# A change to a kernel

A Trainium2 kernel in raw Bass. Each change is traced through the code before it is run; then its result is given, and at the end why.

## The inputs

From the reference program:

~~~python
D_MODEL = 1024
BATCH = 1
SEQ = 1024
DEPTH = 1
DEC_BATCH = 8
DEC_SEQ = 4
PAST_LEN = 1024
PAGE_SIZE = 128
HEAD_DIM = 64
A_HEADS = 8
A_KV_HEADS = 2
A_GROUP = A_HEADS // A_KV_HEADS
IDX_HEADS = 8
IDX_DIM = 64
TOPK_MAX = 256
B_HEADS = 4
N_GROUPS = 3
DILATED_GROUPS = ((128, 1), (512, 4), (2048, 16))
MEM_TOKENS = 256
MEM_HEADS = 4
D_FF = ((8 * D_MODEL // 3 + 255) // 256) * 256
ROPE_THETA = 10000.0
RMS_EPS = 1e-6
BLOCK_Q = 128
A_Q = A_HEADS * HEAD_DIM
A_KV = A_KV_HEADS * HEAD_DIM
IDX_Q = IDX_HEADS * IDX_DIM
B_W = B_HEADS * HEAD_DIM
MEM_W = MEM_HEADS * HEAD_DIM
IN_SPLITS = (A_Q, A_KV, A_KV, IDX_Q, IDX_DIM, IDX_HEADS) + (B_W,) * (3 * N_GROUPS) + (D_MODEL, D_MODEL)
D_IN = sum(IN_SPLITS)
SPLIT_OFFSETS = tuple(int(c) for c in np.cumsum(IN_SPLITS)[:-1])
ATTN_SCALE = HEAD_DIM ** -0.5
IDX_SCALE = (IDX_HEADS * IDX_DIM) ** -0.5
kernel_name = "hybrid_dsa_dilated_gated_decoder_step"
~~~

The reference program's inputs, by name, type and shape:

~~~text
x_prompt: float32 [1, 1024, 1024]
x_sample: float32 [8, 4, 1024]
mem_prompt: float32 [1, 256, 1024]
cache_attn_kv: float32 [1, 80, 128, 2, 2, 64]
cache_idx_k: float32 [1, 80, 128, 64]
cache_win1_kv: float32 [1, 8, 128, 2, 4, 64]
cache_win2_kv: float32 [1, 8, 512, 2, 4, 64]
cache_win3_kv: float32 [1, 8, 1024, 2, 4, 64]
cache_mem_kv: float32 [1, 8, 256, 2, 4, 64]
page_table: int32 [8, 8]
g_mix: float32 [1, 1024]
w_in: float32 [1, 1024, 5704]
w_br_a: float32 [1, 512, 1024]
w_br_b: float32 [1, 256, 1024]
w_out: float32 [1, 1024, 1024]
g_mem: float32 [1, 1024]
w_mem_q: float32 [1, 1024, 256]
w_mem_kv: float32 [1, 1024, 512]
w_mem_o: float32 [1, 256, 1024]
g_ffn: float32 [1, 1024]
w_ffn_in: float32 [1, 1024, 5632]
w_ffn_out: float32 [1, 2816, 1024]
g_final: float32 [1024]
~~~

## The kernel

This version passes the check below. Parts that the changes do not touch are left out, as marked.

~~~python
import numpy as np
import concourse.bass as bass
from concourse import mybir
from contextlib import ExitStack
F32 = mybir.dt.float32
F32R = mybir.dt.float32r
I32 = mybir.dt.int32
ALU = mybir.AluOpType
ACT = mybir.ActivationFunctionType
AX = mybir.AxisListType.X
P = 128
D = 1024
KC = D // P
SEQ = 1024
NT = SEQ // P
# ... lines 16 to 23 left out
HD = 64
AH, AKV = 8, 2
# ... lines 26 to 31 left out
TOPK = 256
# ... lines 33 to 56 left out
SEL_TILES = list(range(TOPK // P, NT))
# ... lines 58 to 75 left out
SEL_OFF = {}
_o = 0
for _i in SEL_TILES:
    SEL_OFF[_i] = _o
    _o += (_i + 1) * P
SEL_OFF["s"] = _o
NKS = PAST + NS
SEL_COLS = _o + NKS
# ... lines 84 to 117 left out
def alloc(nc, ctx):
    def sb(name, shape, dt=F32):
        return ctx.enter_context(nc.sbuf_tensor(name, shape, dt))
# ... lines 121 to 123 left out
    def sem(name):
        handles.append(nc.alloc_semaphore(name))
        return handles[-1]
    ctx.callback(lambda: (nc.clear_and_free_semaphores(handles), nc.all_engine_barrier()))
    return sb, ps, sem
def project_and_select(nc, d, sel, spare):
    ctx = ExitStack()
    with ctx:
        sb, ps, sem = alloc(nc, ctx)
# ... lines 133 to 140 left out
        ident = sb("ident1", [P, P])
# ... lines 142 to 144 left out
        tri = spare
# ... lines 146 to 181 left out
        s_const = sem("s_const")
# ... lines 183 to 210 left out
        s_row = sem("s_row")
# ... lines 212 to 268 left out
        def rows(i):
# ... lines 270 to 318 left out
        with nc.Block() as block:
            @block.sync
            def _(sp):
# ... lines 322 to 378 left out
                sp.dma_start(rope[:, :, :], d["rope"].rearrange("(i p) c -> p i c", p=P)).then_inc(s_const, 16)
                sp.dma_start(tri[:, :], d["tri_idx"]).then_inc(s_const, 16)
                sp.dma_start(new_idx[:, :], d["new_idx"]).then_inc(s_const, 16)
                sp.dma_start(row_sel[:, :, :], d["row_sel"].rearrange("p (a c) -> p a c", a=2)).then_inc(s_const, 16)
# ... lines 383 to 396 left out
                for u in range(2):
                    sp.dma_start(w_rows[:, u:u + 1], zw[u].unsqueeze(1)).then_inc(s_row, 16)
                    sp.dma_start(qis_row[:, u, :], d["z_qi"].rearrange("(u b) (h e) -> u (b h) e", u=2, e=HD)[u]).then_inc(s_row, 16)
# ... lines 400 to 420 left out
            def _(act):
# ... lines 422 to 558 left out
                for s in range(FIRST_STEP[NIDX], len(STEPS)):
# ... lines 560 to 588 left out
                    if SUM_AT <= s < SUM_AT + 3:
# ... lines 590 to 592 left out
                        act.activation(sel[0:NS, o:o + THIRD], pt[0:NS, 1, 0:THIRD], ACT.Copy).then_inc(s_scs, 1)
# ... lines 594 to 610 left out
            def _(pool):
# ... lines 612 to 617 left out
                done = [0]
                def rotate(s):
# ... lines 620 to 635 left out
                    pool.wait_ge(s_pool, done[0])
# ... lines 637 to 644 left out
                pool.wait_ge(s_const, 16 * 4)
# ... lines 646 to 686 left out
            def _(dve):
# ... lines 688 to 741 left out
                def best(group, rnd):
                    arrays = [(NS, SEL_OFF["s"], NKS) if key == "s" else (P, SEL_OFF[key], (key + 1) * P) for key in group]
                    for u, (r, o, n) in enumerate(arrays):
                        if rnd:
                            dve.wait_ge(s_rep, taken[0] - len(group) + 1 + u)
                        dve.max(out=m8[0:r, u, :], in_=sel[0:r, o:o + n]).then_inc(s_max, 1)
# ... lines 748 to 756 left out
                dve.wait_ge(s_const, 16 * 4)
                for p in range(EARLY):
                    weigh(p)
                dve.wait_ge(s_row, 64)
# ... lines 761 to 813 left out
            def _(pe):
# ... lines 815 to 884 left out
                def turn_sample():
                    pe.wait_ge(s_row, 64)
# ... lines 887 to 997 left out
BR, OR = 16, 5
# ... lines 999 to 1015 left out
def attend_window(nc, d, km_t, vm):
    ctx = ExitStack()
    with ctx:
        sb, ps, sem = alloc(nc, ctx)
        ident = sb("ident2", [P, P])
# ... lines 1021 to 1027 left out
        p_t = ps("p_t", [P, 2, 512])
        p_o = ps("p_o", [P, 512])
# ... lines 1030 to 1052 left out
        s_exp = sem("w_exp")
# ... lines 1054 to 1056 left out
        s_pv = sem("w_pv")
# ... lines 1058 to 1069 left out
        with nc.Block() as block:
            @block.sync
            def _(sp):
                sp.dma_start(ident[:, :], d["ident"]).then_inc(s_ident, 16)
                for j in range(NB_J):
# ... lines 1075 to 1081 left out
                    if j >= BR:
                        sp.wait_ge(s_pv, j - BR + 2)
# ... lines 1084 to 1093 left out
            def _(act):
# ... lines 1095 to 1099 left out
                def exp(j):
                    act.wait_ge(s_sm, j + 1)
                    u, w = j % 3, width(j) // BH
                    for h in range(BH):
                        e = act.activation(probs[:, u, h * w:(h + 1) * w], probs[:, u, h * w:(h + 1) * w], ACT.Exp, scale=-1.0,
                                           bias=ob_row[:, j % OR, 256 + h:257 + h], accum_out=ob_row[:, j % OR, 260 + h:261 + h])
                    e.then_inc(s_exp, 1)
                def take_probs(j):
                    act.wait_ge(s_pt, j + 1)
                    if j >= 2:
                        act.wait_ge(s_pv, j - 1)
                    act.activation(probs_t[:, j % 2, 0:512], p_t[:, 0, 0:512], ACT.Copy).then_inc(s_ptA, 1)
# ... lines 1112 to 1119 left out
            def _(pool):
# ... lines 1121 to 1125 left out
                def store_block(j):
                    g, u = B_JOBS[j]
                    pool.wait_ge(s_oev, j + 1)
                    pool.wait_ge(s_exp, j + 1)
# ... lines 1130 to 1136 left out
            def _(dve):
# ... lines 1138 to 1153 left out
                def take_probs(j):
# ... lines 1155 to 1158 left out
                    if j >= 2:
                        dve.wait_ge(s_pv, j - 1)
                    dve.tensor_copy(probs_t[:, j % 2, 512:w], p_t[:, 1, 0:w - 512]).then_inc(s_ptD, 1)
                def take_block(j):
                    dve.wait_ge(s_pv, j + 1)
                    if j >= OR:
                        dve.wait_ge(s_ob[j % OR], stored_b[j - OR])
                    dve.tensor_copy(ob_row[:, j % OR, 0:256], p_o[:, 0:256]).then_inc(s_oev, 1)
                def take_side(j):
                    kind, a, b = SIDE[j]
                    dve.wait_ge(s_pv, j + 1)
# ... lines 1170 to 1188 left out
            def _(pe):
# ... lines 1190 to 1210 left out
                def turn_probs(j):
                    pe.wait_ge(s_exp, j + 1)
# ... lines 1213 to 1216 left out
                    for c in range(width(j) // P):
                        m = pe.transpose(p_t[:, c // 4, c % 4 * P:(c % 4 + 1) * P], probs[:, j % 3, c * P:(c + 1) * P], ident[:, :])
                    m.then_inc(s_pt, 1)
                def side(j):
# ... lines 1221 to 1223 left out
                    if kind == "m":
                        pe.wait_ge(s_min, 16)
                        for i in range(2):
                            pe.transpose(p_o[:, 256 + i * P:256 + (i + 1) * P], m_in[:, i, a * P:(a + 1) * P], ident[:, :])
# ... lines 1228 to 1232 left out
                    else:
                        for i in range(2):
                            pe.transpose(p_o[:, 256 + i * P:256 + (i + 1) * P], k_row[:, i, a * P:(a + 1) * P], ident[:, :])
                def values(j):
# ... lines 1237 to 1248 left out
                    for h in range(BH):
                        for n, v in enumerate(slots):
                            m = pe.matmul(p_o[:, h * HD:(h + 1) * HD], probs_t[:, j % 2, c * P:(c + 1) * P],
                                          b_row[:, v, 512 + h * HD:512 + (h + 1) * HD], start=(n == 0), stop=(n == len(slots) - 1))
                            c += 1
                    m.then_inc(s_pv, 1)
                pe.wait_ge(s_ident, 16)
                for it in range(LAST):
                    for j in turns[it]:
                        turn(j)
                    if it < NB_J:
                        logits(it)
                    if 0 <= it - 2 < NB_J:
# ... lines 1262 to 1290 stand in the diff
            AUX[a + min(b - a - 1, x * span // len(jobs))].append(job)
    for i in range(NT):
        done = UNITS_TO[i + 1] - 1 + (4 if i < NT - 1 else 2)
        AUX[done].append(("d", i, 0))
        AUX[done + 1].append(("e", i, 0))
        AUX[done + 2].append(("w", i, 0))
        AUX[done + 3].append(("f", i, 0))
        AUX[done + 4].append(("g", i, 0))
    return first
FIRST_AUX = fill_aux()
TURN_KINDS_A = ("tri", "q", "k", "b", "d", "w")
TURN_KINDS_D = ("q", "k", "n", "e")
TURN_ORDER = [t for jobs in [FIRST_AUX] + AUX for t in jobs if t[0] not in ("max", "f", "g")]
TURN_AT = {t: n for n, t in enumerate(TURN_ORDER)}
TAKEN_A = [sum(t[0] in TURN_KINDS_A for t in TURN_ORDER[:n + 1]) for n in range(len(TURN_ORDER))]
TAKEN_D = [sum(t[0] in TURN_KINDS_D for t in TURN_ORDER[:n + 1]) for n in range(len(TURN_ORDER))]
def attend_sparse(nc, d, sel, oa, kv_pages, early):
    ctx = ExitStack()
    with ctx:
        sb, ps, sem = alloc(nc, ctx)
        ident = sb("ident_a", [P, P])
        ident_r = sb("ident_ar", [P, P], F32R)
        cur = sb("cur_a", [P, P])
# ... lines 1314 to 1320 stand in the diff
        k_hi = sb("k_hi", [P, AKV, SEQ], F32R)
        k_lo = sb("k_lo", [P, AKV, SEQ], F32R)
        bias_t = sb("bias_t", [P, 2, NT, P], F32R)
        e_t = sb("e_t", [P, NE, 512])
        e_sum = sb("e_sum", [P, 2, AKV, 512])
        ones = sb("ones_a", [P, 32])
        unused = sb("unused_a", [P, 2, 512])
        nm_row = sb("nm_row", [P, 2, HD + AH])
        nm_two = sb("nm_two", [P, 2, AH])
        o_n = sb("o_n", [P, 512])
        den = sb("den_a", [P, AKV, P])
        rden = sb("rden_a", [P, AKV, 4])
# ... lines 1333 to 1335 left out
        p_o = ps("pa_o", [P, 2, 512])
        p_m = ps("pa_m", [P, 2, 512])
        p_t = ps("pa_t", [P, 2, 512])
        s_const = sem("a_const")
        s_set = sem("a_set")
        s_idr = sem("a_idr")
        s_first = sem("a_first")
        s_pages = sem("a_pages")
# ... lines 1344 to 1351 stand in the diff
        s_qm = sem("a_qm")
        s_mx = sem("a_mx")
        s_mxD = sem("a_mxD")
        s_nm = sem("a_nm")
        s_sc = sem("a_sc")
        s_exp = sem("a_exp")
        s_pv = sem("a_pv")
        s_sum = sem("a_sum")
        s_on = sem("a_on")
# ... lines 1361 to 1397 stand in the diff
                sp.dma_start(early["ident"][:, :], d["ident"]).then_inc(s_early, 16)
                sp.dma_start(early["hmask"][:, :], d["head_mask"]).then_inc(s_early, 16)
                sp.dma_start(early["row_exp"][:, :, :], d["row_exp"].rearrange("r (u c) -> r u c", u=2)).then_inc(s_early, 16)
                sp.dma_start(early["q_row"][:, :, :], d["z_qa"].rearrange("r c -> (r c)").rearrange("(u p e) -> p u e", u=2, e=HD)).then_inc(s_early, 16)
                sp.dma_start(early["k_new"][:, :], new[:, 512:640]).then_inc(s_early, 16)
                sp.wait_ge(s_set, 1)
# ... lines 1404 to 1407 left out
            def _(act):
                def take(t):
# ... lines 1410 to 1412 left out
                    n = TURN_AT[t]
                    act.wait_ge(s_turn, n + 1)
                    src = p_t[:, n % 2, :].rearrange("p (a c) -> p a c", c=P)
                    if kind == "tri":
                        out, src = tri_t[:, :], p_t[:, n % 2, 0:P]
                    elif kind == "q":
                        if i >= 3:
                            act.wait_ge(s_sc, UNITS_TO[i - 2])
# ... lines 1421 to 1424 left out
                    elif kind == "d":
                        if i:
                            act.wait_ge(s_turn, TURN_AT[("e", i - 1, 0)] + 1)
                        out, src = den[:, :, :], src[:, 0:AKV, :]
                    elif kind == "w":
                        if i:
# ... lines 1431 to 1439 stand in the diff
                    act.wait_ge(s_sc, k + 1)
                    if k >= NE:
                        act.wait_ge(s_pv, k - NE + 1)
                        act.wait_ge(s_sum, ADD_NO[k - NE] if k - NE in ADD_NO else ADD_NO[k - NE + 2])
                    act.activation(e_t[:, k % NE, :], p_s[:, k % 2, :], ACT.Exp, scale=ATT_SCALE).then_inc(s_exp, 1)
                def out_high(i):
                    act.wait_ge(s_on, i + 1)
                    src, x = out_rows(o_n[:, :], i)
                    act.activation(oa[0][:, :, x], src, ACT.Copy).then_inc(s_ohi, 1)
                act.wait_ge(s_const, 32)
# ... lines 1450 to 1452 left out
                for k in range(len(AUX)):
                    if k < NU:
# ... lines 1455 to 1461 left out
            def _(pool):
                def copy_hi(i, g):
                    pool.wait_ge(s_tA, TAKEN_A[TURN_AT[("q", i, g)]])
                    if i >= 3:
                        pool.wait_ge(s_sc, UNITS_TO[i - 2])
# ... lines 1467 to 1471 left out
                    pool.dma_start(dst[b, 0:keep, :], d["cache_win"][g][b, have - keep:have, :]).then_inc(s_win, 16)
                def add(k):
                    i, g, c = UNITS[k]
                    if k not in ADD_NO:
                        return
                    if c <= 1 and i >= 2:
# ... lines 1478 to 1486 stand in the diff
                pool.memset(ones[:, :], 1.0)
                pool.memset(early["v_new"][:, :], 0.0)
                pool.memset(nm_row[:, :, 0:HD], 0.0).then_inc(s_set, 1)
                pool.wait_ge(s_set, 1)
                for g in range(3):
                    keep = d["new_win_sample"][g].shape[1] - DS
                    new = d["z_b"][g][SEQ:T, :].rearrange("(b t) c -> b t c", t=DS)
                    pool.dma_start(d["new_win_sample"][g][:, keep:keep + DS, :], new[:, :, 256:768]).then_inc(s_win, 16)
                def queries(t):
# ... lines 1496 to 1501 left out
                for t in FIRST_AUX:
                    queries(t)
                for k in range(NU):
                    for t in AUX[k]:
                        queries(t)
                    if k >= 1:
                        add(k - 1)
                add(NU - 1)
                pool.wait_ge(s_win, 16 * 3 * (DB + 1))
            @block.vector
            def _(dve):
                def take(t):
                    kind, i, c = t
                    n = TURN_AT[t]
                    if kind not in TURN_KINDS_D:
                        return
                    dve.wait_ge(s_turn, n + 1)
                    src = p_t[:, n % 2, :].rearrange("p (a c) -> p a c", c=P)
                    if kind == "e":
                        dve.reciprocal(rden[:, :, :], src[:, 0:AKV, 0:P:32]).then_inc(s_tD, 1)
                        return
                    if kind == "n":
                        dve.tensor_tensor(q_m[HD:HD + AH, i % 3, :, :], p_t[HD:HD + AH, n % 2, 0:P].unsqueeze(1).broadcast_to([AH, AH, P]),
                                          ident[HD:HD + AH, HD:HD + AH].unsqueeze(2).broadcast_to([AH, AH, P]), ALU.mult).then_inc(s_tD, 1)
                        return
                    dve.wait_ge(s_tA, TAKEN_A[n])
                    if kind == "q":
                        lo = q_st[HD:P, i % 3, 4 * c:4 * c + 4, :]
                        dve.tensor_tensor(lo, src[HD:P, :, :], lo.bitcast(F32), ALU.subtract).then_inc(s_tD, 1)
                    else:
                        x = slice(i * P, (i + 1) * P)
                        dve.tensor_tensor(k_lo[0:HD, :, x], src[0:HD, 0:2, :], k_hi[0:HD, :, x].bitcast(F32), ALU.subtract).then_inc(s_tD, 1)
                def out_whole(i):
                    dve.wait_ge(s_tA, TAKEN_A[TURN_AT[("w", i, 0)]])
                    dve.wait_ge(s_pv, UNITS_TO[i + 1])
                    if i:
                        dve.wait_ge(s_olo, i)
                    dve.tensor_tensor(o_n[:, :], p_o[:, i % 2, :], wide[:, :], ALU.mult).then_inc(s_on, 1)
                def out_low(i):
                    dve.wait_ge(s_ohi, i + 1)
# ... lines 1542 to 1559 stand in the diff
                dve.wait_ge(s_const, 32)
                dve.tensor_copy(first[:, P:2 * P], cur[:, :]).then_inc(s_first, 1)
                dve.wait_ge(s_first, 1)
                for jobs in [FIRST_AUX] + AUX:
                    for t in jobs:
                        if t[0] == "max":
# ... lines 1566 to 1573 left out
            def _(pe):
                def turn(t):
                    kind, i, c = t
                    n = TURN_AT[t]
                    if n >= 2:
                        if TAKEN_A[n - 2]:
                            pe.wait_ge(s_tA, TAKEN_A[n - 2])
                        if TAKEN_D[n - 2]:
                            pe.wait_ge(s_tD, TAKEN_D[n - 2])
# ... lines 1583 to 1604 stand in the diff
                        for g in range(AKV):
                            m = pe.transpose(p_t[:, n % 2, g * P:(g + 1) * P], den[:, g, :], ident[:, :])
                    elif kind == "w":
                        pe.wait_ge(s_tD, TAKEN_D[TURN_AT[("e", i, 0)]])
                        for h in range(4):
                            for g in range(AKV):
# ... lines 1611 to 1633 stand in the diff
                            pe.wait_ge(s_mxD, x - 1)
                        pe.matmul(p_m[:, x % 2, 0:w], q_st[:, i % 3, h, :], k_hi[:, h // 4, 512 * c:512 * c + w], start=True, stop=True).then_inc(s_mx, 1)
                def scores(k):
                    i, g, c = UNITS[k]
                    if k == 0:
                        pe.wait_ge(s_idr, 1)
                        pe.wait_ge(s_first, 1)
                    if k == UNITS_TO[i]:
                        pe.wait_ge(s_tA, ready_A(i))
                        pe.wait_ge(s_tD, ready_D(i))
                        pe.wait_ge(s_qm, 2 * (i + 1))
                    if k >= 2:
                        pe.wait_ge(s_exp, k - 1)
                    out = p_s[:, k % 2, :]
                    x = slice(c * P, (c + 1) * P)
# ... lines 1649 to 1669 stand in the diff
                        maxes(t[1], t[2])
                    else:
                        turn(t)
                for k in range(len(AUX)):
                    if k < NU:
                        scores(k)
                    if k % 2 and 0 <= k - 3 < NU:
# ... lines 1677 to 1682 left out
def attend_sample_a(nc, d, sel, oa, ob, kv_pages, spare, early):
    ctx = ExitStack()
    with ctx:
        sb, ps, sem = alloc(nc, ctx)
        ident, hmask, row_exp, q_row, k_new, v_new, pages = (early[x] for x in ("ident", "hmask", "row_exp", "q_row", "k_new", "v_new", "pages"))
# ... lines 1688 to 1706 left out
        p_o = ps("p_o3", [P, 512])
        p_t = ps("p_t3", [P, 2, 512])
# ... lines 1709 to 1727 left out
        s_exp = sem("b_exp")
        s_pt = sem("b_pt")
        s_ptev = sem("b_ptev")
        s_pv = sem("b_pv")
# ... lines 1732 to 1744 left out
        with nc.Block() as block:
            @block.sync
            def _(sp):
                for half in range(2):
                    x = slice(HALF * half, HALF * (half + 1))
# ... lines 1750 to 1760 left out
                by_pair = o_row[:, :].rearrange("r (h g e) -> r h g e", h=4, g=AKV)
                for g in range(AKV):
                    sp.dma_start(by_pair[:, :, g, :], d["o_s"][:, 256 * g:256 * g + 256].rearrange("r (h e) -> r h e", h=4)).then_inc(s_orow, 16)
            @block.scalar
            def _(act):
                act.activation(ob[0][:, :, SEQ:T], spare[:, 0:2 * NS].rearrange("p (c r) -> p c r", c=2), ACT.Copy).then_inc(s_obs, 1)
# ... lines 1767 to 1769 left out
                def keys(b):
# ... lines 1771 to 1775 left out
                def rest_high(i):
                    act.wait_ge(s_ct, i + 1)
                    act.activation(ob[0][:, :, i * P:(i + 1) * P], p_t[:, i % 2, 0:256].rearrange("p (a c) -> p a c", a=2), ACT.Copy).then_inc(s_chi, 1)
                def weights(u):
                    act.wait_ge(s_sm, u + 1)
                    act.activation(probs[:, 0:NKS], probs[:, 0:NKS], ACT.Exp, scale=-1.0, bias=st[:, u, 0:1],
                                   accum_out=st[:, u, 1:2]).then_inc(s_exp, 1)
                    for c in range(3):
                        w = min(4, 9 - 4 * c)
                        act.wait_ge(s_pt, 3 * u + c + 1)
                        act.activation(probs_t[:, 4 * c:4 * c + w, :], p_t[:, c % 2, 0:w * P].rearrange("p (a c) -> p a c", c=P),
                                       ACT.Copy).then_inc(s_ptev, 1)
                def shares(half):
                    x = slice(HALF * half, HALF * (half + 1))
                    act.wait_ge(s_diff, half + 1)
                    act.activation(ex[:, :, x, :], ex[:, :, x, :], ACT.Exp).then_inc(s_ex, 1)
                for u in range(2):
                    for b in (range(6) if u == 0 else range(6, DB)):
                        keys(b)
# ... lines 1795 to 1802 left out
                act.activation(oa[0][:, :, SEQ:T], p_n[:, 0:4 * NS].rearrange("p (a c) -> p a c", a=4), ACT.Copy).then_inc(s_ohi, 1)
            @block.gpsimd
            def _(pool):
                pool.memset(probs[:, NKS:9 * P], 0.0).then_inc(s_pad, 1)
                x = slice(HALF, NT)
# ... lines 1808 to 1817 left out
            def _(dve):
# ... lines 1819 to 1823 left out
                for u in range(2):
                    for g in range(AKV):
                        q = dve.tensor_scalar(q_exp[:, u, g * HD:(g + 1) * HD], q_row[:, u, :], hmask[:, g:g + 1], None, ALU.mult)
                q.then_inc(s_qexp, 1)
                def shares(half):
                    x = slice(HALF * half, HALF * (half + 1))
# ... lines 1830 to 1853 left out
                def out(u):
                    dve.wait_ge(s_exp, u + 1)
                    chain(dve.reciprocal(st[:, u, 2:3], st[:, u, 1:2]))
                    chain(dve.tensor_scalar(st[:, u, 3:5], hmask[:, 0:2], st[:, u, 2:3], None, ALU.mult))
                    dve.wait_ge(s_pv, 4 * u + 4)
                    chain(dve.tensor_scalar(o_half[:, u, 0, :], p_o[:, 0:HD], st[:, u, 3:4], None, ALU.mult))
                    dve.scalar_tensor_tensor(out=o_half[:, u, 1, :], in0=p_o[:, HD:P], scalar=st[:, u, 4:5], in1=o_half[:, u, 0, :],
# ... lines 1861 to 1886 left out
            def _(pe):
# ... lines 1888 to 1912 left out
                def bias_and_new(u):
                    if u:
                        pe.wait_ge(s_sm, 1)
                    bias = sel[0:NS, SEL_OFF["s"]:SEL_OFF["s"] + NKS]
# ... lines 1917 to 1931 left out
                def values(u):
                    for c in range(3):
                        pe.wait_ge(s_exp, u + 1)
# ... lines 1935 to 1945 left out
                    for k in range(9):
                        for b in range(4):
# ... lines 1948 to 1950 left out
                            if k == 8:
                                m.then_inc(s_pv, 1)
# ... lines 1953 to 1975 left out
class InverseRoot:
    def __init__(self, name, sem, inv, p_sum, p_inv, ones, ident, st):
        self.inv, self.p_sum, self.p_inv, self.ones, self.ident, self.st = inv, p_sum, p_inv, ones, ident, st
        self.s_sum, self.s_mean, self.s_root, self.s_col, self.s_wide, self.s_inv = (sem(f"{name}_{x}") for x in ("sum", "mn", "root", "col", "wide", "inv"))
    def tensor_sum(self, pe, more=(), from_tile=TILES):
# ... lines 1981 to 1986 left out
        m.then_inc(self.s_sum, 1)
# ... lines 1988 to 1999 left out
    def vector_mean(self, dve):
        dve.wait_ge(self.s_sum, 1)
# ... lines 2002 to 2017 left out
def merge(nc, d, oa, ob, h_t, n, inv, w_first, gains):
    ctx = ExitStack()
    with ctx:
        sb, ps, sem = alloc(nc, ctx)
        ident = sb("ident6", [P, P])
# ... lines 2023 to 2032 left out
        s_const = sem("e_const")
# ... lines 2034 to 2055 left out
        with nc.Block() as block:
            @block.sync
            def _(sp):
# ... lines 2059 to 2084 left out
                sp.dma_start(ident[:, :], d["ident"]).then_inc(s_const, 16)
# ... lines 2086 to 2185 left out
            def _(pe):
                def turn_x(i):
                    r = NS if i == NT else P
                    if i == 0:
                        pe.wait_ge(s_const, 16)
# ... lines 2191 to 2197 left out
                for s, (m, t) in enumerate(steps):
# ... lines 2199 to 2209 left out
                    parts = [(oa, 0, 4, 0), (ob, 4, 6, 1)] if m < KC else [(n, 0, KC, 0)]
# ... lines 2211 to 2221 left out
def attend_mem(nc, d, km_t, vm, h_t, n, inv_in, inv_out, w_first, w_first_r, gains, kept):
    ctx = ExitStack()
    with ctx:
        sb, ps, sem = alloc(nc, ctx)
        ident = sb("ident7", [P, P])
        ones = sb("ones7", [P, 2])
# ... lines 2228 to 2249 left out
        p_t = ps("p_t7", [P, 2, 512])
        p_o = ps("p_o7", [P, 512])
        p_x = ps("p_x7", [P, 512])
        s_const = sem("f_const")
# ... lines 2254 to 2256 left out
        s_q = sem("f_q")
# ... lines 2258 to 2260 left out
        s_k = [sem(f"f_k{u}") for u in range(2)]
        s_v = sem("f_v")
# ... lines 2263 to 2279 left out
        s_nm = sem("f_nm")
        s_exp = sem("f_exp")
# ... lines 2282 to 2284 left out
        s_pv = sem("f_pv")
        s_rd = sem("f_rd")
        s_row = sem("f_row")
# ... lines 2288 to 2300 left out
        root = InverseRoot("f_n", sem, inv_in, p_x, [p_t[:, 0, :], p_t[:, 1, :]], ones, ident, sb("root7", [P, 3, TILES]))
# ... lines 2302 to 2310 left out
        with nc.Block() as block:
            @block.sync
            def _(sp):
                sp.dma_start(ident[:, :], d["ident"]).then_inc(s_const, 16)
                sp.dma_start(ones[:, :], d["ones"][:, 0:2]).then_inc(s_const, 16)
                for b in range(DB):
# ... lines 2317 to 2319 left out
                    sp.dma_start(k_in[:, b % 2, :, :], src[:, :, 0:256]).then_inc(s_k[b % 2], 16)
                    sp.dma_start(v_s[:, b, :, :], src[:, :, 256:512]).then_inc(s_v, 16)
# ... lines 2322 to 2330 left out
            def _(act):
                def split_hi(f):
                    u = f % 2
                    if f >= 2:
                        act.wait_ge(s_w[u], 16)
                        act.wait_ge(s_q, NQ)
# ... lines 2337 to 2349 left out
                for b in range(DB):
# ... lines 2351 to 2353 left out
                    act.activation(k_t[:, b % 2, :], p_t[:, b % 2, :], ACT.Copy).then_inc(s_ktev, 1)
# ... lines 2355 to 2357 left out
                act.activation(probs_s[:, :], p_x[:, 256:512], ACT.Exp, scale=ATT_SCALE, bias=st[:, 1:2], accum_out=st[:, 2:3]).then_inc(s_se, 1)
# ... lines 2359 to 2368 left out
                for it in range(LAST):
                    i = it - 2
                    if 0 <= i < NT:
                        act.wait_ge(s_pt, i + 1)
                        if i >= 2:
                            act.wait_ge(s_pv, i - 1)
                        act.activation(probs_t[:, i % 2, 0:512], p_t[:, 0, :], ACT.Copy).then_inc(s_ptA, 1)
                    i = it - 1
                    if 0 <= i < NT:
                        act.wait_ge(s_nm, i + 1)
# ... lines 2379 to 2383 left out
                        e.then_inc(s_exp, 1)
# ... lines 2385 to 2422 left out
            def _(dve):
# ... lines 2424 to 2435 left out
                def queries(s):
                    t, c = THIRDS[s // 2], s % 2
                    x = slice(t * THIRD, (t + 1) * THIRD)
                    dve.wait_ge(s_q, s + 1)
# ... lines 2440 to 2474 left out
                for it in range(LAST):
                    i = it - 3
                    if 0 <= i < NT:
                        dve.wait_ge(s_pv, i + 1)
# ... lines 2479 to 2482 left out
                        dve.tensor_tensor(om_row[:, i % 2, :].rearrange("p (h e) -> p h e", h=BH), p_o[:, 0:256].rearrange("p (h e) -> p h e", h=BH),
                                          den[:, i % 4, :].unsqueeze(2).broadcast_to([P, BH, HD]), ALU.mult).then_inc(s_row, 1)
                    i = it - 2
                    if 0 <= i < NT:
                        dve.wait_ge(s_pt, i + 1)
                        if i >= 2:
                            dve.wait_ge(s_pv, i - 1)
                        dve.tensor_copy(probs_t[:, i % 2, 512:1024], p_t[:, 1, :]).then_inc(s_ptD, 1)
                    i = it
                    if i < NT:
                        dve.wait_ge(s_qk, i + 1)
                        if i >= 2:
                            dve.wait_ge(s_exp, i - 1)
# ... lines 2496 to 2498 left out
                        dve.tensor_scalar(top[:, i % 2, :], rden[:, i % 2, :], -ATT_SCALE, None, ALU.mult).then_inc(s_nm, 1)
# ... lines 2500 to 2526 left out
            def _(pe):
                def turn_mem(b):
                    pe.wait_ge(s_k[b % 2], 16 * (b // 2 + 1))
# ... lines 2530 to 2556 left out
                def mem_values():
                    pe.wait_ge(s_sptev, 1)
                    pe.wait_ge(s_v, 16 * DB)
# ... lines 2560 to 2565 left out
                for s in range(NQ):
# ... lines 2567 to 2569 left out
                    for k in range(KC):
# ... lines 2571 to 2578 left out
                        if k == KC - 1:
                            m.then_inc(s_q, 1)
# ... lines 2581 to 2590 left out
                    if s == 0:
                        pe.wait_ge(s_const, 32)
# ... lines 2593 to 2732 left out
def feed_forward(nc, d, h_t, n, n_raw, inv, w_first, w_first_r, gains, products):
    ctx = ExitStack()
    with ctx:
        sb, ps, sem = alloc(nc, ctx)
        ident = sb("ident8", [P, P])
        ones = sb("ones8", [P, 2])
# ... lines 2739 to 2747 left out
        p_t = ps("p_t8", [P, 2, 512])
        root = InverseRoot("g_r", sem, inv, p_t[:, 0, :], [p_t[:, 1, :], p_t[:, 0, :]], ones, ident, sb("root8", [P, 3, TILES]))
        s_id, s_const = sem("g_id"), sem("g_const")
# ... lines 2751 to 3268 left out
def run_phases(nc, d):
    d["g_s"] = nc.dram_tensor("g_s", (DFF, T), F32).ap()
    with ExitStack() as outer:
        def on(stack, name, shape, dt=F32, side="left"):
            return stack.enter_context(nc.sbuf_tensor(name, shape, dt, side=side))
        with ExitStack() as mixers:
            with ExitStack() as choice:
                sel = on(choice, "sel", [P, SEL_COLS], side="right")
# ... lines 3277 to 3359 left out
~~~

## The check

Each version is built for the chip and then run in the instruction-level simulator with its race detector on. The run must end, and the outputs must be finite and agree with the reference within bounds. A version can fail by a data race, a semaphore race, a deadlock, NaN or inf, wrong values, a read of memory that it has not written, or a refusal by the build. The simulator fills memory that was never written with NaN and refuses most reads of bytes that still belong to an earlier tile.

## Change 1, to the kernel above

~~~diff
--- before.py
+++ after.py
@@ -1262,29 +1262,31 @@
                         turn_probs(it - 2)
                     if 0 <= it - 3 < NB_J:
                         values(it - 3)
-UNITS = [(i, g, c) for i in range(NT) for c in range(i + 1) for g in range(AKV)]
+TILE = tuple(reversed(range(NT)))
+KS = 5
+UNITS = [(i, g, c) for i in range(NT) for c in range(TILE[i] + 1) for g in range(AKV)]
 NU = len(UNITS)
 UNITS_TO = [sum(1 for u in UNITS if u[0] < i) for i in range(NT + 1)]
 NE = 6
-ADDS = [k for k, (i, g, c) in enumerate(UNITS) if (i == 0 or c) and not c == NT - 1]
+ADDS = [k for k, (i, g, c) in enumerate(UNITS) if c]
 ADD_NO = {k: n + 1 for n, k in enumerate(ADDS)}
 ADDS_TO = [sum(1 for k in ADDS if k < UNITS_TO[i]) for i in range(NT + 1)]
-MAXES = [(i, h, c) for i in range(NT) for h in range(AH) for c in range((i + 4) // 4)]
+MAXES = [(i, h, c) for i in range(NT) for h in range(AH) for c in range((TILE[i] + 4) // 4)]
 MAX_AT = {m: x for x, m in enumerate(MAXES)}
 AUX = [[] for _ in range(NU + 8)]
 def fill_aux():
-    first = [("tri", 0, 0)]
-    for i in range(2):
-        first += [("q", i, 0), ("q", i, 1), ("k", i, 0)]
-    first += [("max", 0, h) for h in range(AH)] + [("n", 0, 0)]
+    def ahead(i):
+        bias = [("b", i, c) for c in range((TILE[i] + 4) // 4)] if TILE[i] in SEL_TILES else []
+        return bias + [("max", i, h) for h in range(AH)] + [("n", i, 0)]
+    first = [("k", t, 0) for t in range(NT // 2)] + [("q", 0, 0), ("q", 0, 1)] + [("k", t, 0) for t in range(NT // 2, NT)]
+    first += ahead(0) + [("q", 1, 0), ("q", 1, 1), ("tri", 0, 0)]
+    small = NT - len(SEL_TILES)
     for i in range(NT):
-        jobs = []
-        if i + 1 < NT:
-            if i + 1 in SEL_TILES:
-                jobs += [("b", i + 1, c) for c in range((i + 5) // 4)]
-            jobs += [("max", i + 1, h) for h in range(AH)] + [("n", i + 1, 0)]
+        jobs = ahead(i + 1) if i + 1 < NT - small else []
         if i + 2 < NT:
-            jobs += [("q", i + 2, 0), ("q", i + 2, 1), ("k", i + 2, 0)]
+            jobs += [("q", i + 2, 0), ("q", i + 2, 1)]
+            if i + 2 >= NT - small:
+                jobs += ahead(i + 2)
         a, b = UNITS_TO[i], UNITS_TO[i + 1]
         span = max(1, b - a - 1)
         for x, job in enumerate(jobs):
@@ -1314,7 +1316,7 @@
         first = sb("first_a", [P, 2 * P])
         tri_t = sb("tri_t", [P, P], F32R)
         a_q = sb("a_q", [P, 2, AH, 2, HD])
-        a_k = sb("a_k", [P, 2, AKV, 2, HD])
+        a_k = sb("a_k", [P, KS, AKV, 2, HD])
         v_a = sb("v_a", [P, NT, AKV * HD])
         q_st = sb("q_st", [P, 3, AH, P], F32R)
         q_m = sb("q_m", [P, 3, AH, P], F32R)
@@ -1344,8 +1346,9 @@
         s_kv = sem("a_kv")
         s_early = sem("a_early")
         s_win = sem("a_win")
-        s_row = [sem(f"a_row{u}") for u in range(2)]
-        s_v = [sem(f"a_v{u}") for u in range(2)]
+        s_q = [sem(f"a_q{u}") for u in range(2)]
+        s_k = [sem(f"a_k{u}") for u in range(KS)]
+        s_v = sem("a_v")
         s_turn = sem("a_turn")
         s_tA = sem("a_tA")
         s_tD = sem("a_tD")
@@ -1361,37 +1364,46 @@
         s_ohi = sem("a_ohi")
         s_olo = sem("a_olo")
         def masked(i, c):
-            return i in SEL_TILES or c == i
+            return TILE[i] in SEL_TILES or c == TILE[i]
         def out_rows(x, i):
-            return x.rearrange("p (h c) -> p h c", c=P), slice(i * P, (i + 1) * P)
+            return x.rearrange("p (h c) -> p h c", c=P), slice(TILE[i] * P, (TILE[i] + 1) * P)
         def ready_A(i):
-            return max(TAKEN_A[TURN_AT[t]] for t in TURN_ORDER if t[1] <= i and t[0] in ("tri", "q", "k", "b"))
+            return max(TAKEN_A[TURN_AT[t]] for t in TURN_ORDER if t[0] in ("tri", "k") or t[1] <= i and t[0] in ("q", "b"))
         def ready_D(i):
-            return max(TAKEN_D[TURN_AT[t]] for t in TURN_ORDER if t[1] <= i and t[0] in ("q", "k", "n"))
+            return max(TAKEN_D[TURN_AT[t]] for t in TURN_ORDER if t[0] == "k" or t[1] <= i and t[0] in ("q", "n"))
         with nc.Block() as block:
             @block.sync
             def _(sp):
-                def load_tile(i):
+                def load_queries(i):
                     if i >= 2:
-                        sp.wait_ge(s_turn, TURN_AT[("k", i - 2, 0)] + 1)
-                    rows = d["z_a"][i * P:(i + 1) * P, :]
+                        sp.wait_ge(s_turn, TURN_AT[("q", i - 2, 1)] + 1)
+                    rows = d["z_a"][TILE[i] * P:(TILE[i] + 1) * P, :]
                     queries = rows[:, 0:512].rearrange("p (h e) -> p h e", h=AH)
-                    keys = rows[:, 512:640].rearrange("p (g e) -> p g e", g=AKV)
                     for c in range(2):
-                        sp.dma_start(a_q[:, i % 2, :, c, :], queries).then_inc(s_row[i % 2], 16)
-                        sp.dma_start(a_k[:, i % 2, :, c, :], keys).then_inc(s_row[i % 2], 16)
-                    sp.dma_start(v_a[:, i, :], rows[:, 640:768]).then_inc(s_v[i % 2], 16)
+                        sp.dma_start(a_q[:, i % 2, :, c, :], queries).then_inc(s_q[i % 2], 16)
+                def load_keys(t):
+                    if t >= KS:
+                        sp.wait_ge(s_turn, TURN_AT[("k", t - KS, 0)] + 1)
+                    keys = d["z_a"][t * P:(t + 1) * P, 512:640].rearrange("p (g e) -> p g e", g=AKV)
+                    for c in range(2):
+                        sp.dma_start(a_k[:, t % KS, :, c, :], keys).then_inc(s_k[t % KS], 16)
                 def load_page(q):
                     pg = sp.value_load(pages[0:1, q:q + 1], min_val=0, max_val=d["n_phys"] - 1)
                     sp.dma_start(kv_pages[:, q // NPG, q % NPG, :], d["cache_attn_kv"][bass.ds(pg, 1), :, :].rearrange("a p c -> (a p) c")).then_inc(s_kv, 16)
+                sp.dma_start(ident[:, :], d["ident"]).then_inc(s_const, 16)
+                for t in range(KS):
+                    load_keys(t)
+                    if t == 1:
+                        load_queries(0)
+                for t in range(KS, NT):
+                    load_keys(t)
                 sp.dma_start(cur[:, :], d["att_mask"][:, P:2 * P]).then_inc(s_const, 16)
-                sp.dma_start(ident[:, :], d["ident"]).then_inc(s_const, 16)
-                load_tile(0)
-                load_tile(1)
+                sp.dma_start(v_a[:, :, :], d["z_a"][0:SEQ, 640:768].rearrange("(i p) c -> p i c", p=P)).then_inc(s_v, 16)
+                load_queries(1)
                 sp.dma_start(pages[:, :], d["page_table"].rearrange("b j -> (b j)").unsqueeze(0)).then_inc(s_pages, 16)
                 sp.wait_ge(s_pages, 16)
                 for i in range(2, NT):
-                    load_tile(i)
+                    load_queries(i)
                     for q in range(PAGED * NPG * (i - 2) // (NT - 2), PAGED * NPG * (i - 1) // (NT - 2)):
                         load_page(q)
                 new = d["z_a"][SEQ:T, :]
@@ -1431,9 +1443,9 @@
                             act.wait_ge(s_on, i)
                         out, src = wide[:, :], p_t[:, n % 2, :]
                     else:
-                        if i >= 4:
+                        if i >= 2:
                             act.wait_ge(s_sc, UNITS_TO[i - 1])
-                        w = min(4, i + 1 - 4 * c)
+                        w = min(4, TILE[i] + 1 - 4 * c)
                         out, src = bias_t[:, i % 2, 4 * c:4 * c + w, :], src[:, 0:w, :]
                     act.activation(out, src, ACT.Copy).then_inc(s_tA, 1)
                 def exp(k):
@@ -1478,9 +1490,6 @@
                         pool.wait_ge(s_turn, TURN_AT[("d", i - 2, 0)] + 1)
                     pool.wait_ge(s_exp, k + 1)
                     out, e = e_sum[:, i % 2, g, :], e_t[:, k % NE, :]
-                    if i == 0:
-                        pool.tensor_copy(out, e).then_inc(s_sum, 1)
-                        return
                     if c >= 2:
                         pool.wait_ge(s_sum, ADD_NO[k - 2])
                     pool.tensor_tensor(out, e_t[:, (k - 2) % NE, :] if c == 1 else out, e, ALU.add).then_inc(s_sum, 1)
@@ -1542,18 +1551,19 @@
                     src, x = out_rows(o_n[:, :], i)
                     dve.tensor_tensor(oa[1][:, :, x], src, oa[0][:, :, x].bitcast(F32), ALU.subtract).then_inc(s_olo, 1)
                 def row_max(i, h):
-                    n = (i + 1) * P
-                    for c in range((i + 4) // 4):
+                    t = TILE[i]
+                    n = (t + 1) * P
+                    for c in range((t + 4) // 4):
                         x = MAX_AT[(i, h, c)]
                         w = min(512, n - 512 * c)
-                        bias = sel[:, SEL_OFF[i] + 512 * c:SEL_OFF[i] + 512 * c + w] if i in SEL_TILES else first[:, 2 * P - n:2 * P]
+                        bias = sel[:, SEL_OFF[t] + 512 * c:SEL_OFF[t] + 512 * c + w] if t in SEL_TILES else first[:, 2 * P - n:2 * P]
                         out = nm_two[:, i % 2, h:h + 1] if c else nm_row[:, i % 2, HD + h:HD + h + 1]
                         dve.wait_ge(s_mx, x + 1)
                         dve.tensor_tensor_reduce(out=unused[:, x % 2, 0:w], in0=p_m[:, x % 2, 0:w], in1=bias, scale=-1.0, scalar=3.0e38,
                                                  op0=ALU.add, op1=ALU.min, accum_out=out).then_inc(s_mxD, 1)
                     if h == AH - 1:
                         dve.wait_ge(s_mxD, x + 1)
-                        if i >= 4:
+                        if t >= 4:
                             dve.tensor_tensor(nm_row[:, i % 2, HD:HD + AH], nm_row[:, i % 2, HD:HD + AH], nm_two[:, i % 2, :], ALU.min).then_inc(s_nm, 1)
                 dve.memset(k_lo[HD:HD + AH, :, :].bitcast(F32), 1.0)
                 dve.memset(first[:, 0:P], 0.0)
@@ -1583,22 +1593,23 @@
                     if kind == "tri":
                         m = pe.transpose(p_t[:, n % 2, 0:P], cur[:, :], ident[:, :])
                     elif kind == "q":
-                        pe.wait_ge(s_row[i % 2], 64 * (i // 2 + 1))
+                        pe.wait_ge(s_q[i % 2], 32 * (i // 2 + 1))
                         for h in range(4):
                             m = pe.transpose(p_t[:, n % 2, h * P:(h + 1) * P], a_q[:, i % 2, 4 * c + h, :, :].rearrange("p a e -> p (a e)"), ident[:, :])
                     elif kind == "k":
+                        pe.wait_ge(s_k[i % KS], 32 * (i // KS + 1))
                         for g in range(AKV):
-                            m = pe.transpose(p_t[:, n % 2, g * P:(g + 1) * P], a_k[:, i % 2, g, :, :].rearrange("p a e -> p (a e)"), ident[:, :])
+                            m = pe.transpose(p_t[:, n % 2, g * P:(g + 1) * P], a_k[:, i % KS, g, :, :].rearrange("p a e -> p (a e)"), ident[:, :])
                     elif kind == "b":
-                        for x in range(min(4, i + 1 - 4 * c)):
-                            o = SEL_OFF[i] + (4 * c + x) * P
+                        for x in range(min(4, TILE[i] + 1 - 4 * c)):
+                            o = SEL_OFF[TILE[i]] + (4 * c + x) * P
                             m = pe.transpose(p_t[:, n % 2, x * P:(x + 1) * P], sel[:, o:o + P], ident[:, :])
                     elif kind == "n":
                         if i == 0:
                             pe.wait_ge(s_set, 1)
-                        pe.wait_ge(s_mxD, MAX_AT[(i, AH - 1, 0)] + (i + 4) // 4)
-                        if i >= 4:
-                            pe.wait_ge(s_nm, i - 3)
+                        pe.wait_ge(s_mxD, MAX_AT[(i, AH - 1, 0)] + (TILE[i] + 4) // 4)
+                        if TILE[i] >= 4:
+                            pe.wait_ge(s_nm, i + 1)
                         m = pe.transpose(p_t[0:HD + AH, n % 2, 0:P], nm_row[:, i % 2, :], ident[:, :])
                     elif kind == "e":
                         pe.wait_ge(s_tA, TAKEN_A[TURN_AT[("d", i, 0)]])
@@ -1611,23 +1622,24 @@
                                 m = pe.matmul(p_t[g * HD:(g + 1) * HD, n % 2, h * P:(h + 1) * P],
                                               rden[:, g, h:h + 1].broadcast_to([P, HD]), ident[:, :], start=True, stop=True)
                     else:
-                        pe.wait_ge(s_sum, ADDS_TO[i + 1])
-                        parts = [e_sum[:, i % 2, :, :]]
-                        if i == NT - 1:
-                            pe.wait_ge(s_exp, NU)
-                            parts.append(e_t[:, (NU - 2) % NE:(NU - 2) % NE + 2, :])
+                        if TILE[i]:
+                            pe.wait_ge(s_sum, ADDS_TO[i + 1])
+                            x = e_sum[:, i % 2, :, :]
+                        else:
+                            pe.wait_ge(s_exp, UNITS_TO[i + 1])
+                            x = e_t[:, UNITS_TO[i] % NE:UNITS_TO[i] % NE + 2, :]
                         for g in range(AKV):
-                            for x in parts:
-                                for h in range(4):
-                                    m = pe.matmul(p_t[32 * h:32 * h + 32, n % 2, g * P:(g + 1) * P], ones[:, :], x[:, g, h * P:(h + 1) * P],
-                                                  start=(x is parts[0]), stop=(x is parts[-1]))
+                            for h in range(4):
+                                m = pe.matmul(p_t[32 * h:32 * h + 32, n % 2, g * P:(g + 1) * P], ones[:, :], x[:, g, h * P:(h + 1) * P],
+                                              start=True, stop=True)
                     m.then_inc(s_turn, 1)
                 def maxes(i, h):
-                    n = (i + 1) * P
+                    n = (TILE[i] + 1) * P
                     if h == 0:
-                        pe.wait_ge(s_tA, TAKEN_A[TURN_AT[("k", i, 0)]])
-                        pe.wait_ge(s_tD, TAKEN_D[TURN_AT[("k", i, 0)]])
-                    for c in range((i + 4) // 4):
+                        need = max(TURN_AT[("q", i, 1)], TURN_AT[("k", TILE[i], 0)])
+                        pe.wait_ge(s_tA, TAKEN_A[need])
+                        pe.wait_ge(s_tD, TAKEN_D[need])
+                    for c in range((TILE[i] + 4) // 4):
                         x = MAX_AT[(i, h, c)]
                         w = min(512, n - 512 * c)
                         if x >= 2:
@@ -1649,21 +1661,19 @@
                     m = pe.matmul(out, k_hi[:, g, x], q_st[:, i % 3, 4 * g:4 * g + 4, :], start=True, stop=False)
                     m = pe.matmul(out, k_lo[0:HD + AH, g, x], q_m[0:HD + AH, i % 3, 4 * g:4 * g + 4, :], start=False, stop=not masked(i, c))
                     if masked(i, c):
-                        mask = bias_t[:, i % 2, c, :] if i in SEL_TILES else tri_t[:, :]
+                        mask = bias_t[:, i % 2, c, :] if TILE[i] in SEL_TILES else tri_t[:, :]
                         m = pe.matmul(out, ident_r[:, :], mask.unsqueeze(1).broadcast_to([P, 4, P]), start=False, stop=True)
                     m.then_inc(s_sc, 1)
                 def values(k):
                     i, _, c = UNITS[k]
                     pe.wait_ge(s_exp, k + AKV)
-                    if c == 0:
-                        pe.wait_ge(s_v[i % 2], 16 * (i // 2 + 1))
-                        if i >= 1:
-                            pe.wait_ge(s_v[(i - 1) % 2], 16 * ((i - 1) // 2 + 1))
-                        if i >= 2:
-                            pe.wait_ge(s_on, i - 1)
+                    if k == 0:
+                        pe.wait_ge(s_v, 16)
+                    if c == 0 and i >= 2:
+                        pe.wait_ge(s_on, i - 1)
                     for g in range(AKV):
                         e = slice(g * HD, (g + 1) * HD)
-                        pe.matmul(p_o[e, i % 2, :], v_a[:, c, e], e_t[:, (k + g) % NE, :], start=(c == 0), stop=(c == i)).then_inc(s_pv, 1)
+                        pe.matmul(p_o[e, i % 2, :], v_a[:, c, e], e_t[:, (k + g) % NE, :], start=(c == 0), stop=(c == TILE[i])).then_inc(s_pv, 1)
                 pe.wait_ge(s_const, 32)
                 for t in FIRST_AUX:
                     if t[0] == "max":
~~~

### Trace

1. The hunks in order.
- Schedule: `TILE` = (7,6,...,0) and `KS = 5` are new. `UNITS`, `ADDS` and `MAXES` now use `TILE[i]`. `fill_aux` puts all eight "k" turns in `first`, then `ahead(0)`, the queries of position 1 and "tri".
- Buffers: `a_k` grows from 2 to 5 slots.
- Semaphores: `s_row` (2) and `s_v` (2) become `s_q` (2), `s_k` (5) and a single `s_v`.
- Helpers: `masked`, `out_rows`, `ready_A` and `ready_D` use `TILE`.
- SP: `load_tile` splits into `load_queries` and `load_keys`. The `ident` load goes first, and the `cur` load moves behind all key loads. `v_a` is one DMA.
- ACT: the "b" guard becomes `i >= 2`, with its width from `TILE[i]`.
- Pool: the copy for `i == 0` is removed.
- DVE: `row_max` uses `t = TILE[i]`.
- PE: waits on `s_q` and `s_k`, new waits for "b", "n", "d" and `maxes`, and a new `stop` in `values`.

2. Units by hand. Position 0 is tile 7, 8 columns by 2 groups = 16 units; position 1 has 14; position 7 has 2. NU = 2*(8+7+...+1) = 72, so `UNITS_TO` is 0, 16, 30, 42, 52, 60, 66, 70, 72. AUX has 80 slots. For i = 7, `done` = 71 + 2 = 73, and "g" lands in 77, inside 80. For i = 6, `done` = 69 + 4 = 73 as well, so "d" 6 precedes "d" 7 in one slot, then "e" 6 and "e" 7 in 74. ACT's take of "d" 7 waits for the turn of "e" 6. PE's "e" 6 needs only the taking of "d" 6, and "e" 7 (two turns after "d" 7) needs "d" 7 taken. No cycle arises there.

3. Sums. `ADDS` is every unit with c > 0. For c = 1 the add reads `e_t[(k - 2) % NE]` and `e_t[k % NE]`, so both first columns enter the sum. ACT reuses a slot under `ADD_NO[k - NE] if k - NE in ADD_NO else ADD_NO[k - NE + 2]`. A missing key would need a c = 0 unit of tile 0 as k - NE, that is k - NE = 70 and k = 76, past NU. Earlier c = 0 units have c = 1 two units later. The lookup holds. For tile 0, "d" reads `e_t` slots 70 % 6 = 4 and 5 after `s_exp` reaches 72, and no later exp overwrites them.

4. Space. One `a_k` slot is 2*2*64*4 = 1024 bytes per partition, so growth is 3072 bytes. The total cannot be formed because allocations are left out, and no verdict rests on it. The semaphores go from 4 to 8 here.

5. Value load. `d["z_a"][0:SEQ, 640:768].rearrange("(i p) c -> p i c", p=P)` gives 128 x 8 x 128, matching `v_a`, with partitions in dim 0. The rearrangement into several partitions is on the DRAM side. PE's first `values` waits `s_v` for 16, the full completion count, and later ones come behind it on the PE queue. Closed.

6. Startup turn order. `first` opens ("k",0,0), ("k",1,0), ("k",2,0), ("k",3,0), ("q",0,0), ("q",0,1), ("k",4,0) to ("k",7,0). `TURN_ORDER` drops only "max", "f" and "g", so `TURN_AT[("k", 0, 0)]` = 0, k1 = 1, k2 = 2, and k4 = 6.

7. SP startup by hand. The first instruction loads `ident` and adds 16 to `s_const`. Next `load_keys(0)`, `load_keys(1)`, `load_queries(0)` and `load_keys(2)` to `load_keys(4)`, none with a wait: t < 5 and i < 2. Then `for t in range(KS, NT): load_keys(t)` starts at t = 5, and the guard is `sp.wait_ge(s_turn, TURN_AT[("k", t - KS, 0)] + 1)`, that is `s_turn` >= 1. Only after t = 5, 6 and 7 does SP issue `sp.dma_start(cur[:, :], ...).then_inc(s_const, 16)`. At t = 5, `s_const` can therefore have reached only 16 from SP.

8. Who raises `s_turn`? The printed increment is `m.then_inc(s_turn, 1)` at the end of PE's `turn`. Does PE reach a turn before `cur` lands? Its program, after the definitions, starts with `pe.wait_ge(s_const, 32)` and only then `for t in FIRST_AUX:`. That wait is an unchanged context line, directly after `values`. It needs both 16s, `ident` and `cur`.

9. The cycle, then: PE waits for `s_const` = 32, which needs the `cur` DMA; that DMA stands on SP's stream behind a wait for `s_turn` >= 1; `s_turn` stays 0 until PE passes its wait. Could another party supply the missing 16? The old SP code had exactly two `s_const` loads, `cur` and `ident`, both issued first, with all waits at 32. The omitted SP lines stand after `sp.wait_ge(s_set, 1)`, behind the stuck point. Other engines' printed code adds nothing to `s_const`. The old form was free of this since `load_tile(0)` and `load_tile(1)` had no wait and both constants preceded them. An engine's stream cannot step over its own wait: the Trainium skill's hang debugging page names an unsatisfiable set of semaphore waits as a first cause.

10. Does a smaller fault come before the stall? Printed ACT and DVE startup also wait for `s_const` >= 32. DVE's earlier memsets touch `k_lo` and `first` as before. Pool runs its memsets and window DMAs, unchanged. The SP key loads go to five distinct slots, each with its own semaphore, and both copies of a slot total 32 on it. No reused byte is touched before the stall.

11. Remaining places, briefly. "b" takes for i >= 2 wait `UNITS_TO[i - 1]` before reusing slot i % 2, which covers every unit of position i - 2. "n" waits `s_nm` >= i + 1 while `TILE[i] >= 4`, and positions 0 to 3 give 1 to 4, matching the four increments. `maxes` takes the later of the query turn and the key turn of tile `TILE[i]`; for position 0 that is k7, the last key turn. These close.

12. Weighing. The SP/PE cycle is certain on every schedule, because it rests on program order on both queues and on a count of 16 against 32. It comes before any compute of the changed schedule. Space is open but has only small growth. The forecast is that the sparse attention phase never starts its first turn, and the run is reported as a deadlock.

Verdict before the run: it deadlocks (chance of passing: 2 in 100).

### Result

The version deadlocked.

~~~text
DeadlockException: Deadlock detected!
simulate(): machine quiescent with 20 timeline(s) still parked — deadlock:
  core 0 I-10269: parked on SemWait { wait: SyncWait { sync_type: semaphore, id: 116, ant_name: Some("a_turn"), wait_mode: sem_ge_imm, wait_value: Some(1), wait_reg: None }, receive_overhead_ns: 0 }
  core 0 I-10985: parked on SemWait { wait: SyncWait { sync_type: semaphore, id: 100, ant_name: Some("a_const"), wait_mode: sem_ge_imm, wait_value: Some(32), wait_reg: None }, receive_overhead_ns: 8 }
  core 0 I-11430: parked on SemWait { wait: SyncWait { sync_type: semaphore, id: 117, ant_name: Some("a_tA"), wait_mode: sem_ge_imm, wait_value: Some(5), wait_reg: None }, receive_overhead_ns: 35 }
[cut]
~~~

## Trying a fix

Step 9 found this: SP is parked at `a_turn` >= 1, another stream at `a_const` >= 32; the message is cut. Issue `cur` before the guarded key loads. The same kind of self-wait lies ahead: DVE's "f" 7 precedes "g" 6 but needs `s_olo` >= 7; stagger position 7.

~~~diff
--- before.py
+++ after.py
@@ -1293,5 +1293,5 @@
             AUX[a + min(b - a - 1, x * span // len(jobs))].append(job)
     for i in range(NT):
-        done = UNITS_TO[i + 1] - 1 + (4 if i < NT - 1 else 2)
+        done = UNITS_TO[i + 1] - 1 + (4 if i < NT - 1 else 3)
         AUX[done].append(("d", i, 0))
         AUX[done + 1].append(("e", i, 0))
@@ -1396,7 +1396,7 @@
                     if t == 1:
                         load_queries(0)
+                sp.dma_start(cur[:, :], d["att_mask"][:, P:2 * P]).then_inc(s_const, 16)
                 for t in range(KS, NT):
                     load_keys(t)
-                sp.dma_start(cur[:, :], d["att_mask"][:, P:2 * P]).then_inc(s_const, 16)
                 sp.dma_start(v_a[:, :, :], d["z_a"][0:SEQ, 640:768].rearrange("(i p) c -> p i c", p=P)).then_inc(s_v, 16)
                 load_queries(1)
~~~

Both constants now precede every `s_turn` wait. Position 7 starts at slot 74, so "w" 6 reads `rden` before "e" 7 rewrites it, and "g" 6 precedes "f" 7; its "g" lands in 78, inside 80 slots. Space is settled, since the failing version reached simulation. The likely handling of "f" and "g" in ACT's left-out lines fits this order. The remaining risk is a race in the reversed schedule or an untranslated tile number in left-out lines; passing is likelier than not. Chance of passing: 80 in 100.

The patched version passed the check.

The run confirms that the patched version ends and passes; it was not run on a chip. The patch cures the stall. It gives up `cur` behind the last three key loads; a semaphore of its own for `cur` could keep that place only if the waits of PE and DVE for `cur`, and DVE's copy of it into `first`, also moved behind the turns that the guarded loads need (not run). Moving position 7 one slot later was not tested alone. "DVE's "f" 7 precedes "g" 6 but needs `s_olo` >= 7" guesses the left-out dispatch: the slots are printed, the calls are not. It would also be of another kind than the stall, DVE waiting for its own later instruction, where the stall is a cycle of SP and PE.

## Why change 1 failed

The rule comes from the code: each engine runs its own instructions in order, and a count cannot be met by an increment that stands behind a wait for what the waiter does only after its own wait. The earlier kernel issued both constants before `load_tile(0)`, so no wait stood before them. The hang page names an unsatisfiable set of semaphore waits as a cause, so a chip would hang too (not run).

The stall hid a second fault, which no run showed. The turns of positions 6 and 7 stood in the order e6, e7, w6, w7, and nothing held DVE's e7 write of `rden` until PE's w6 had read it. One buffer for two positions needs the earlier position's last read ordered before the later one's write. With w6 before e7 on PE's queue, DVE's wait for the turn of e7 covers that read.

The trace in hindsight. The forecast was right. Steps 7 to 9 decided it. Step 1 misread three small things, on which nothing rests: PE's "b" turn gets a new range and offset but no new wait, `ADDS` tests only `c`, and `ready_A` and `ready_D` do not use `TILE`. The space total that step 4 left open is settled: the version built and ran to the stall.

Step 2 found e6 and e7 together in slot 74 but tested the turns only for a cycle. It did not ask whether DVE's e7 could overwrite `rden` before PE's w6, nor in which order "f" and "g" of the two positions stand, and step 11 left both open too. The patched version puts w6 before e7 and g6 before f7, with the last "g" in slot 78 of 0 to 79.

To carry over. When a load moves behind a guarded loop on its issuing queue, check whether the guard's semaphore is raised by an engine that first waits for that load. When the new schedule puts two positions' turns in one slot, check each single buffer for a later write before the earlier read, as well as for cycles.
